# A change to a kernel

A Trainium2 kernel in Tile. Each change is traced through the code before it is run; then its result is given, and at the end why.

## The inputs

From the reference program:

~~~python
D_MODEL = 1024
BATCH = 1
SEQ = 1024
DEPTH = 1
MIX_WIDTH = D_MODEL
M_HEADS = 4
M_HEAD_DIM = (MIX_WIDTH // 2) // M_HEADS
M_WIDTH = M_HEADS * M_HEAD_DIM
CONV_WIDTH = 4
CHUNK = 64
D_HEADS = 4
D_HEAD_DIM = (MIX_WIDTH // 2) // (2 * D_HEADS)
D_WIDTH = D_HEADS * 2 * D_HEAD_DIM
Q_BLOCK = 128
P_HEADS = 8
N_KEYS = 128
N_EXPERTS = N_KEYS * N_KEYS
P_TOPK = 16
P_QUERY_DIM = 256
P_HALF = P_QUERY_DIM // 2
TOKEN_BLOCK = 128
EPS = 1e-6
NEG = -1e30
kernel_name = "hybrid_mlstm_diffattn_peer_block"
_drawn_inputs = setup_inputs
def setup_inputs(seed: int = 0) -> dict:
    key = jax.random.key(seed)
    ks = jax.random.split(key, 24)
    L, D = DEPTH, D_MODEL
    n_in = 4 * M_WIDTH + 2 * M_HEADS + 3 * D_WIDTH
    nrm = lambda k, shape, s: jax.random.normal(k, shape, jnp.float32) * s
    f_bias = jnp.linspace(3.0, 6.0, M_HEADS, dtype=jnp.float32)
    gate_b = jnp.concatenate([
        nrm(ks[7], (L, M_HEADS), 0.1),
        f_bias[None, :] + nrm(ks[8], (L, M_HEADS), 0.1)], axis=-1)
    return {
        "x": nrm(ks[0], (BATCH, SEQ, D), 1.0),
        "c": nrm(ks[1], (BATCH, D), 1.0),
        "ada_w": nrm(ks[2], (L, D, 6 * D), 0.5 * D ** -0.5),
        "ada_b": nrm(ks[3], (L, 6 * D), 0.02),
        "norm1_g": 1.0 + nrm(ks[4], (L, D), 0.02),
        "w_in": nrm(ks[5], (L, D, n_in), D ** -0.5),
        "conv_w": nrm(ks[6], (L, CONV_WIDTH, 2 * M_WIDTH), CONV_WIDTH ** -0.5),
        "conv_b": nrm(ks[9], (L, 2 * M_WIDTH), 0.02),
        "mlstm_gate_b": gate_b,
        "mlstm_norm_g": 1.0 + nrm(ks[10], (L, M_WIDTH), 0.02),
        "lambda_q1": nrm(ks[11], (L, D_HEAD_DIM), 0.1),
        "lambda_k1": nrm(ks[12], (L, D_HEAD_DIM), 0.1),
        "lambda_q2": nrm(ks[13], (L, D_HEAD_DIM), 0.1),
        "lambda_k2": nrm(ks[14], (L, D_HEAD_DIM), 0.1),
        "diff_norm_g": 1.0 + nrm(ks[15], (L, 2 * D_HEAD_DIM), 0.02),
        "w_out": nrm(ks[16], (L, MIX_WIDTH, D), MIX_WIDTH ** -0.5),
        "norm2_g": 1.0 + nrm(ks[17], (L, D), 0.02),
        "peer_w_query": nrm(ks[18], (L, D, P_HEADS * P_QUERY_DIM), D ** -0.5),
        "peer_sub_keys": nrm(ks[19], (L, P_HEADS, 2, N_KEYS, P_HALF), P_HALF ** -0.5),
        "peer_u": nrm(ks[20], (L, N_EXPERTS, D), D ** -0.5),
        "peer_v": nrm(ks[21], (L, N_EXPERTS, D), 0.1),
        "final_g": 1.0 + nrm(ks[22], (D,), 0.02),
    }
def setup_inputs(seed=0):
    import zlib
    import numpy as np
    out = dict(_drawn_inputs(seed))
    spreads = {}
    factors = {'ada_b': 3.179,
     'norm1_g': 8.0,
     'conv_b': 26.708,
     'mlstm_norm_g': 8.0,
     'lambda_q1': 3.076,
     'lambda_k1': 8.0,
     'lambda_q2': 8.0,
     'lambda_k2': 8.0,
     'diff_norm_g': 8.0,
     'norm2_g': 8.0,
     'peer_w_query': 3.554,
     'peer_sub_keys': 3.564,
     'peer_u': 3.933,
     'peer_v': 3.54,
     'final_g': 8.096}
    for name, (base, spread) in spreads.items():
        noise = np.random.default_rng([zlib.crc32(name.encode()), seed]).standard_normal(out[name].shape)
        drawn = base * np.exp(spread * noise) if base else spread * noise
        out[name] = __import__('jax').numpy.asarray(drawn.astype(out[name].dtype))
    for name, factor in factors.items():
        out[name] = (out[name] * factor).astype(out[name].dtype)
    return out
~~~

## The kernel

This version passes the check below. Parts that the changes do not touch are left out, as marked.

~~~python
import math
from contextlib import ExitStack, contextmanager
import concourse.bass as bass
import concourse.tile as tile
from concourse import mybir
from concourse._compat import with_exitstack
F32 = mybir.dt.float32
F32R = mybir.dt.float32r
F16 = mybir.dt.float16
BF16 = mybir.dt.bfloat16
I32 = mybir.dt.int32
U32 = mybir.dt.uint32
U16 = mybir.dt.uint16
AF = mybir.ActivationFunctionType
OP = mybir.AluOpType
# ... lines 16 to 18 left out
P = 128
T = 1024
D = 1024
NC = D // P
EPS = 1e-6
NEG = -1e30
HM = 4
HD = 4
PH = 8
TOPK = 16
LAM0 = 0.8 - 0.6 * math.exp(0.0)
ROWN = [TOPK // (i + 1) for i in range(TOPK)]
ROWS = [sum(ROWN[:i]) for i in range(TOPK)]
NCAND = sum(ROWN)
GROUPS = [2, 2, 2, 2]
DENSE = [2, 3, 4, 5]
GSC = 2.0 ** 14
PG, PU, PD = 100000, 200000, 300000
NBM = max(GROUPS)
# ... lines 38 to 40 left out
def kernel_body(ctx: ExitStack, tc: tile.TileContext, x, c_col, ada_w, ada_b, ada_bc, n1c,
                             w_in, conv_w, conv_b, gate_b, mngc, lq1, lk1, lq2, lk2, dngc, w_out,
                             n2c, n2r, wq, skT, pu, puT, pv, fg, out, dbg=None):
    nc = tc.nc
    pool = lambda name, bufs, **k: ctx.enter_context(tc.tile_pool(name=name, bufs=bufs, **k))
    con = pool("con", 1)
    gat = pool("gat", 1)
    psg = pool("psg", 1, space=PSUM)
    drm = pool("drm", 1, space=DRAM)
    front_ctx = ctx.enter_context(ExitStack())
    fr = front_ctx.enter_context(tc.tile_pool(name="fr", bufs=1))
    psb = front_ctx.enter_context(tc.tile_pool(name="psb", bufs=5, space=PSUM))
    pv3 = pv.rearrange("(i j) d -> i j d", j=P)
    J, JG = 4, 8
    def bank(name):
# ... lines 56 to 62 stand in the diff
    nc.vector.tensor_scalar(ident, jp, 0.0, None, op0=OP.is_equal)
    identb = con.tile([P, P], BF16, name="identb")
    nc.vector.tensor_copy(identb, ident)
    mask_lt = con.tile([P, P], BF16, name="mask_lt")
    nc.vector.tensor_scalar(mask_lt, jp, 0.0, NEG, op0=OP.is_lt, op1=OP.mult)
    mask_gt = con.tile([P, P], BF16, name="mask_gt")
    nc.vector.tensor_scalar(mask_gt, jp, 0.0, NEG, op0=OP.is_gt, op1=OP.mult)
# ... lines 70 to 77 stand in the diff
    nc.gpsimd.iota(iota16, pattern=[[1, TOPK], [0, TOPK]], base=0, channel_multiplier=0,
                   allow_small_or_imprecise_dtypes=True)
    startc = con.tile([P, TOPK, TOPK], F16, name="startc")
    rown = con.tile([P, TOPK, TOPK], F16, name="rown")
    for m in range(TOPK):
        nc.gpsimd.memset(startc[:, m], float(ROWS[m]))
        nc.gpsimd.memset(rown[:, m], float(ROWN[m - 1]) if m else 0.0)
    cc = con.tile([P, NC], F32, name="cc")
    nc.sync.dma_start(cc, c_col)
    sc = con.tile([P, NC], F32, name="sc")
    nc.scalar.activation(sc, cc, AF.Silu)
    adab = con.tile([P, 48], F32, name="adab")
    nc.sync.dma_start(adab, ada_bc)
    n1 = con.tile([P, NC], F32, name="n1")
    nc.sync.dma_start(n1, n1c)
    n2 = con.tile([P, NC], F32, name="n2")
    nc.sync.dma_start(n2, n2c)
    cw = con.tile([P, 8, 4], F32, name="cw")
    nc.sync.dma_start(cw, conv_w)
    cb_ = con.tile([P, 8], F32, name="cb_")
    nc.sync.dma_start(cb_, conv_b)
    gb = con.tile([64, 1], F32, name="gb")
# ... lines 100 to 102 left out
    mng = con.tile([P, HM + HD], F32, name="mng")
    nc.sync.dma_start(mng[:, 0:HM], mngc)
    dng = con.tile([P, 1], F32, name="dng")
    nc.sync.dma_start(dng, dngc)
    for h in range(HD):
        nc.vector.tensor_scalar(mng[:, HM + h:HM + h + 1], dng, 1.0 - LAM0, None, op0=OP.mult)
    lmb = fr.tile([P, 4, 64], F32, tag="t2", name="lmb", bufs=T2)
    for i, l in enumerate((lq1, lk1, lq2, lk2)):
        nc.sync.dma_start(lmb[:, i, :], bcast(l))
    lsum = con.tile([P, 2], F32, name="lsum")
    ljunk = fr.tile([P, 64], F32, tag="t2", name="ljunk", bufs=T2)
# ... lines 114 to 116 left out
    lexp = con.tile([P, 2], F32, name="lexp")
    nc.scalar.activation(lexp, lsum, AF.Exp)
    nlam = con.tile([P, 1], F32, name="nlam")
    nc.vector.tensor_sub(nlam, lexp[:, 1:2], lexp[:, 0:1])
    nc.vector.tensor_scalar(nlam, nlam, -LAM0, None, op0=OP.add)
# ... lines 122 to 128 stand in the diff
            if cb == 0:
                nc.vector.tensor_scalar(tmp, w, sc[:, 0:1], None, op0=OP.mult)
            else:
                nc.vector.scalar_tensor_tensor(tmp, w, sc[:, cb:cb + 1], tmp, op0=OP.mult, op1=OP.add)
            yield
        out.append(tmp)
    def mod_col(g, tmp):
        ps = gbank("ps_mod")
        for j in range(4):
            nc.tensor.matmul(ps[:, 2 * j:2 * j + 2], tmp[:, j * P:(j + 1) * P], ones[:, 0:2], start=True, stop=True)
        nc.vector.tensor_add(modc[:, g * 4:g * 4 + 4], ps[:, 0:8:2], adab[:, g * 4:g * 4 + 4])
    def mod_row(g, tmp, key, mulrow):
        ps = gbank("ps_modr")
        nc.tensor.matmul(ps[0:1], ones[:, 0:1], tmp, start=True, stop=True)
        r = fr.tile([1, 3, 512], F32, tag="t8", name="mrow", bufs=T8)
# ... lines 144 to 146 left out
        if mulrow is not None:
            nc.sync.dma_start(r[:, 2], mulrow[:, h * 512:(h + 1) * 512])
            nc.vector.scalar_tensor_tensor(r[:, 0], r[:, 0], 1.0, r[:, 2], op0=OP.add, op1=OP.mult)
        nc.sync.dma_start(rows_d[key][:, h * 512:(h + 1) * 512], r[:, 0])
    def row_tile(src, name):
        r = fr.tile([P, D], F32, tag="kv", name=name, bufs=KV)
        nc.sync.dma_start(r, bcast(src))
        return r
    B1 = modc[:, 0:8]
    A1 = con.tile([P, NC], F32, name="A1")
    B2 = modc[:, 24:32]
    A2 = con.tile([P, NC], F32, name="A2")
    def mod_first():
        for g in range(4):
            o = []
            for _ in mod_sum(g, o):
# ... lines 163 to 174 left out
    NDB = len(DENSE)
    TS = 16
    G_d = drm.tile([NDB * P // TS, P, P, TS], F32, name="G_d")
    hT_d = drm.tile([P, NC, NDB * P], F32, name="hT_d")
    x1_d = drm.tile([T, D], F32, name="x1_d")
    kd_d = drm.tile([HD, P, T], F32, name="kd_d")
    vd_d = drm.tile([T, 512], F32, name="vd_d")
    h2_d = drm.tile([T, D], F32, name="h2_d")
    Cst = fr.tile([P, HM, 129], F32, name="Cst")
    mst = con.tile([HM, 1], F32, name="mst")
    nc.vector.memset(mst, 0.0)
    hist = con.tile([P, 8, 3], F32, name="hist")
# ... lines 187 to 190 left out
    def rsqrt(r, v, t):
# ... lines 192 to 195 left out
        nc.vector.tensor_scalar(t, t, -0.5, 1.5, op0=OP.mult, op1=OP.add)
        nc.vector.tensor_mul(r, r, t)
    def rms_rstd(src, n, name):
        ms = fr.tile([P, 1], F32, tag="ms", name="ms", bufs=4)
        junk = fr.tile([P, D], BF16, tag="t2", name="junk", bufs=T2)
        nc.scalar.activation(junk[:, :n], src, AF.Square, accum_out=ms)
        nc.vector.tensor_scalar(ms, ms, 1.0 / n, EPS, op0=OP.mult, op1=OP.add)
        sq = fr.tile([P, 1], F32, tag="sq", name="sq", bufs=4)
        r = fr.tile([P, 1], F32, tag="rstd", name=name, bufs=4)
        rsqrt(r, ms, sq)
        return r
    def split(hi, lo, full):
        nc.vector.tensor_copy(hi, full)
        nc.gpsimd.tensor_tensor(lo, full, hi, op=OP.subtract)
    def to_T(rows, nb, c, scale, bias, hT, spill=None):
# ... lines 211 to 223 stand in the diff
        nc.sync.dma_start(w, src)
        ws = fr.tile([P, 2, 512], F32R, tag="ws", name="ws", bufs=WS)
        nc.scalar.activation(ws[:, 0], w, AF.Copy)
        wcnt[0] += 1
        if wcnt[0] % WSPL == 0:
# ... lines 229 to 232 left out
    def pair(ps, n):
        return ps[:, :2 * n].rearrange("p (f n) -> p f n", f=2)
    PASSES = ((0, 0), (1, 0), (0, 1))
    def proj(wsrc, col, hT, nb, mode, evac):
        n = nb * P
        m = 4 if mode == "T" else nb
        acc = [bank("ps_pj") for _ in range(2)]
        out = [acc[f // 2][:, f % 2 * n:f % 2 * n + n] for f in range(4)] if mode == "T" else acc
        for kb in range(NC):
            ws = wsplit(wsrc[kb * P:(kb + 1) * P, col:col + 512])
            next(background[0], None)
            for f in range(m):
                for i, (a, b) in enumerate(PASSES):
                    st, sp = kb == 0 and i == 0, kb == NC - 1 and i == 2
                    if mode == "T":
                        st, sp = st and f % 2 == 0, sp and f % 2 == 1
                        nc.tensor.matmul(out[f], ws[:, a, f * P:(f + 1) * P], hT[:, b, kb, :n], start=st, stop=sp)
                    else:
                        nc.tensor.matmul(out[f], hT[:, b, kb, f * P:(f + 1) * P], ws[:, a], start=st, stop=sp)
        for f in range(2):
            evac(f, acc[f])
    wg = fr.tile([P, NC, 40], F32, tag="t2", name="wg", bufs=T2)
    nc.vector.memset(wg, 0.0)
    wgs = fr.tile([P, 2, NC, 40], F32R, name="wgs")
    with nc.allow_non_contiguous_dma(reason="eight gate columns"):
        nc.sync.dma_start(wg[:, :, 0:HM], w_in[:, 2048:2052].rearrange("(kb p) j -> p kb j", p=P))
        nc.sync.dma_start(wg[:, :, 32:32 + HM], w_in[:, 2052:2056].rearrange("(kb p) j -> p kb j", p=P))
    split(wgs[:, 0], wgs[:, 1], wg)
    def mlstm_rows(hT, nb):
        n = nb * P
        ps = bank("ps_gate")
        for kb in range(NC):
            for i, (a, b) in enumerate(PASSES):
                nc.tensor.matmul(ps[0:40, :n], wgs[:, a, kb], hT[:, b, kb, :n],
                                 start=kb == 0 and i == 0, stop=kb == NC - 1 and i == 2)
        ab = fr.tile([HM, 2, NBM * P], F32, tag="gab", name="gab")
        gs = fr.tile([HM, 5, NBM * P], F32, tag="t8", name="gs", bufs=T8)
        a_, b_ = ab[:, 0, :n], ab[:, 1, :n]
        ig, z, u, e0, d = (gs[:, i, :n] for i in range(5))
        nc.scalar.activation(ig, ps[0:HM, :n], AF.Identity, bias=gb[0:HM])
        nc.scalar.activation(z, ps[32:32 + HM, :n], AF.Identity, bias=gb[32:32 + HM])
        nc.scalar.activation(u, z, AF.Abs)
        nc.scalar.activation(e0, u, AF.Exp, scale=-1.0)
        nc.scalar.activation(u, e0, AF.Identity, bias=ones[0:HM, 0:1])
        nc.vector.scalar_tensor_tensor(d, u, -1.0, e0, op0=OP.add, op1=OP.subtract)
        nc.scalar.activation(u, u, AF.Ln)
        nc.vector.scalar_tensor_tensor(z, z, 0.0, d, op0=OP.min, op1=OP.add)
        nc.vector.tensor_sub(z, z, u)
        for b in range(nb):
            s = slice(b * P, (b + 1) * P)
            nc.vector.tensor_tensor_scan(b_[:, s], sel1, z[:, s], 0.0, op0=OP.mult, op1=OP.add)
        nc.vector.tensor_sub(a_, ig, b_)
        return a_, b_
    KS = P ** -0.5
    def mlstm_chunk(first, b, a_, b_, qT, kT, v, mo, mix):
        s = slice(b * P, (b + 1) * P)
        M = fr.tile([HM, P], F32, tag="M", name="M", bufs=2)
        nc.vector.tensor_tensor_scan(M, a_[:, s], a_[:, s], mst[:, 0:1], op0=OP.max, op1=OP.max)
        R = Rst[b % 2]
        nc.vector.tensor_copy(R[0:HM], a_[:, s])
# ... lines 293 to 300 stand in the diff
        nc.vector.tensor_scalar(dg, ident[0:HM, 0:HM], dgm[:, 0:1], None, op0=OP.mult)
        nc.vector.tensor_add(mst, b_[:, b * P + P - 1:b * P + P], M[:, P - 1:P])
        ps = bank("ps_R")
        nc.tensor.transpose(ps[:, 0:P], R, ident)
        if not first:
            nc.tensor.matmul(ps[:, P:P + HM], ones[0:HM, :], dg, start=True, stop=True)
        acol = fr.tile([P, HM], F32, tag="acol", name="acol", bufs=2)
        nc.vector.tensor_copy(acol, ps[:, 0:HM])
        ex = fr.tile([P, P], F32, tag="ex", name="ex", bufs=2)
        ne = P + HM if not first else P
        nc.scalar.activation(ex[:, 0:ne - 32], ps[:, 32:ne], AF.Exp)
        inter, enm, wsc, dec = ex[:, 0:HM], ex[:, 32:32 + HM], ex[:, 64:64 + HM], ex[:, 96:96 + HM]
# ... lines 313 to 319 stand in the diff
            nc.scalar.activation(Dw[:, h * P:(h + 1) * P], pb[:, h * P:(h + 1) * P], AF.Exp, bias=acol[:, h:h + 1])
        p2 = bank("ps_sc")
        for h in range(HM):
            nc.tensor.matmul(p2[:, h * P:(h + 1) * P], kT[:, h, s], qT[:, h, s], start=True, stop=True)
        nc.vector.scalar_tensor_tensor(Dw, p2, KS, Dw, op0=OP.mult, op1=OP.mult)
        yield
        num = fr.tile([P, HM, 129], F32, tag="t2", name="num", bufs=T2)
        for hh in range(2):
# ... lines 328 to 333 left out
            else:
                p4 = bank("ps_qc")
                for j in range(2):
                    h = 2 * hh + j
                    nc.tensor.matmul(p4[:, j * 129:j * 129 + 129], qT[:, h, s], Cst[:, h, :], start=True, stop=True)
                    nc.scalar.activation(num[:, h], p4[:, j * 129:j * 129 + 129], AF.Copy, scale=inter[:, h:h + 1])
                nc.vector.tensor_add(num[:, 2 * hh:2 * hh + 2], p3[:, 0:258].rearrange("p (j e) -> p j e", j=2),
                                     num[:, 2 * hh:2 * hh + 2])
        yield
        p5 = bank("ps_kt")
        for h in range(HM):
            nc.tensor.transpose(p5[:, h * P:(h + 1) * P], kT[:, h, s], ident)
        kw = fr.tile([P, 512], F32, tag="t2", name="kw", bufs=T2)
# ... lines 347 to 349 left out
        for hh in range(2):
# ... lines 351 to 354 left out
            for j in range(2):
# ... lines 356 to 358 left out
                else:
                    nc.vector.scalar_tensor_tensor(Cst[:, h, :], Cst[:, h, :], dec[:, h:h + 1],
                                                   p6[:, j * 129:j * 129 + 129], op0=OP.mult, op1=OP.add)
        yield
# ... lines 363 to 367 left out
        hm = fr.tile([P, HM, P], F32, tag="t2", name="hm", bufs=T2)
        nc.vector.tensor_mul(hm, num[:, :, 0:128], dn[:, 1, :, None].to_broadcast([P, HM, P]))
        ms = fr.tile([P, HM], F32, tag="hms", name="hms", bufs=2)
        for h in range(HM):
            nc.vector.scalar_tensor_tensor(num[:, h, 0:128], hm[:, h], 1.0, hm[:, h], op0=OP.mult, op1=OP.mult,
                                           accum_out=ms[:, h:h + 1])
        nc.vector.tensor_scalar(ms, ms, 1.0 / P, EPS, op0=OP.mult, op1=OP.add)
# ... lines 375 to 381 stand in the diff
        pass
    def att_heads(t0, nb, dq, mix):
        ms = fr.tile([P, NBM, HD], F32, tag="ams", name="ams", bufs=1)
        units = []
        for h in range(HD):
            for b in range(nb):
                u = Unit()
                u.h, u.b, u.i, u.end = h, b, t0 + b, t0 + nb
                u.dq, u.mix, u.ms, u.first, u.units = dq, mix, ms, b == 0, units
                units.append(u)
        return units, ms
    def att_load(u):
        kT = fr.tile([P, T], F32, tag="kv", name="akT", bufs=KV)
        nc.sync.dma_start(kT[:, :u.end * P], kd_d[u.h, :, 0:u.end * P])
        vh = fr.tile([P, 8, P], F32, tag="kv", name="avh", bufs=KV)
        nc.sync.dma_start(vh[:, :u.end], vd_d[0:u.end * P, u.h * P:(u.h + 1) * P].rearrange("(s p) e -> p s e", p=P))
        for w in u.units:
            if w.h == u.h:
                w.kT, w.vh = kT, vh
    def att_S(u):
# ... lines 402 to 407 left out
        e = fr.tile([P, 2, T], F32, tag="t8", name="ae", bufs=T8)
        st = fr.tile([P, 2, 8], F32, tag="ast", name="ast", bufs=3)
        for p in range(2):
            S = []
            for j, (s0, wd) in enumerate(parts):
                ps = bank("ps_S")
                last = j == npt - 1
                nc.tensor.matmul(ps[:, :wd], u.dq[p * 64:(p + 1) * 64, h, b * P:(b + 1) * P],
# ... lines 416 to 419 left out
                S.append(ps)
# ... lines 421 to 423 left out
            for j, (s0, wd) in enumerate(parts):
                nc.scalar.activation(e[:, p, s0:s0 + wd], S[j][:, :wd], AF.Exp, scale=SCL, bias=st[:, p, 2:3],
# ... lines 426 to 430 left out
        nc.scalar.activation(e[:, 0, :w], e[:, 0, :w], AF.Copy, scale=st[:, 0, 6:7])
        nc.vector.scalar_tensor_tensor(e[:, 0, :w], e[:, 1, :w], st[:, 1, 7:8], e[:, 0, :w], op0=OP.mult, op1=OP.add)
        u.e = e
    def att_V(u):
        h, b, i, e = u.h, u.b, u.i, u.e
        po = bank("ps_o")
        for s0 in range(0, i + 1, 4):
            m = min(4, i + 1 - s0)
# ... lines 439 to 449 stand in the diff
    def att_end(nb, mix, ms):
        nc.vector.tensor_scalar(ms[:, :nb], ms[:, :nb], 1.0 / P, EPS, op0=OP.mult, op1=OP.add)
# ... lines 452 to 494 stand in the diff
                nc.vector.tensor_scalar(cv[:, :n], pre[:, f, 0:n], cw[:, g, 0:1], None, op0=OP.mult)
# ... lines 496 to 516 stand in the diff
        for k in range(len(units)):
            if k + 1 < len(units):
                att_S(units[k + 1])
            next(steps, None)
            att_V(units[k])
            if k % 2:
# ... lines 523 to 576 stand in the diff
        nc.vector.match_replace(tmp, vals[:, 0:8], src, NEG * 3e8)
        nc.vector.max(vals[:, 8:16], tmp)
        nc.vector.max_index(idx[:, 8:16], vals[:, 8:16], tmp)
    def route(sv, si, dense):
        cand = fr.tile([P, PH, NCAND], F32, tag="cand", name="cand", bufs=1)
        v4 = sv.rearrange("p (h two) k -> p h two k", two=2)
        s0, s1 = v4[:, :, 0], v4[:, :, 1]
        for i0, ni in ((0, 1), (1, 1), (2, 1), (3, 1), (4, 1), (5, 3), (8, 8)):
            w = ROWN[i0]
            dst = cand[:, :, ROWS[i0]:ROWS[i0] + ni * w].rearrange("p h (i j) -> p h i j", j=w)
            nc.vector.tensor_tensor(dst, s0[:, :, i0:i0 + ni, None].to_broadcast([P, PH, ni, w]),
                                    s1[:, :, None, 0:w].to_broadcast([P, PH, ni, w]), op=OP.add)
        fv = fr.tile([P, PH, TOPK], F32, tag="fv", name="fv", bufs=2)
        fp = fr.tile([P, PH, TOPK], U32, tag="fp", name="fp", bufs=2)
        c2 = fr.tile([P, NCAND], F32, tag="c2", name="c2", bufs=2)
        for h in range(PH):
            top16(fv[:, h], fp[:, h], cand[:, h], c2)
        KK = PH * TOPK
        pos = fr.tile([P, PH, TOPK], F16, tag="pos", name="pos", bufs=1)
        nc.vector.tensor_copy(pos, fp)
        sf = fr.tile([P, PH, TOPK], F16, tag="sf", name="sf", bufs=1)
        ds = fr.tile([P, 2, PH, TOPK], F16, tag="ds", name="ds", bufs=1)
        si4 = si.rearrange("p (h two) k -> p two h k", two=2)
        nc.vector.tensor_copy(sf, si4[:, 0])
        nc.vector.tensor_copy(ds, si4)
        nc.vector.tensor_tensor(ds[:, 0, :, 1:], sf[:, :, 1:], sf[:, :, :TOPK - 1], op=OP.subtract)
        tab = fr.tile([P, 2, PH, TOPK, TOPK], F16, tag="t8", name="tab", bufs=T8)
        big = fr.tile([P, 2, PH, TOPK, TOPK], F16, tag="t8", name="big", bufs=T8)
        for i in range(2):
            nc.scalar.activation(tab[:, i], ds[:, i, :, :, None].to_broadcast([P, PH, TOPK, TOPK]), AF.Copy)
        over = lambda c: c[:, None].to_broadcast([P, PH, TOPK, TOPK])
        each = lambda v: v[:, :, None, :].to_broadcast([P, PH, TOPK, TOPK])
        ge, pr = big[:, 0], big[:, 1]
        ii = fr.tile([P, 2, KK], F32, tag="ii", name="ii", bufs=2)
        iv = ii.rearrange("p two (h k) -> p two h k", h=PH)
        jj = fr.tile([P, PH, TOPK], F16, tag="jj", name="jj", bufs=1)
# ... lines 613 to 616 left out
        nc.vector.tensor_tensor(ge, each(pos), over(startc), op=OP.is_ge)
        nc.vector.tensor_tensor(pr, ge, tab[:, 0], op=OP.mult)
        total(iv[:, 0])
        nc.vector.tensor_tensor(pr, ge, over(rown), op=OP.mult)
        total(jj)
        nc.vector.tensor_sub(jj, pos, jj)
# ... lines 623 to 629 stand in the diff
        nc.vector.tensor_reduce(zz, g, axis=AX, op=OP.add)
# ... lines 631 to 649 stand in the diff
        pass
    def g_start(tb, ei, eT, g):
        o = Block()
        o.tb, o.ei, o.eT, o.g = tb, ei, eT, g
        return o
    def g_u(o, k):
        if k == 0:
            o.h2 = gat.tile([P, D], F32, tag="grow", name="h2r", bufs=2)
            nc.sync.dma_start(o.h2, h2_d[o.tb * P:(o.tb + 1) * P, :])
            o.z = gat.tile([P, P], F32, tag="z", name="z", bufs=2)
        u = gat.tile([P, D], F32, tag="gx", name="gu", bufs=GB)
        nc.gpsimd.indirect_dma_start(out=u, out_offset=None, in_=pu,
                                     in_offset=bass.IndirectOffsetOnAxis(ap=o.ei[:, k:k + 1], axis=0))
        nc.vector.scalar_tensor_tensor(u, u, 1.0, o.h2, op0=OP.mult, op1=OP.mult, accum_out=o.z[:, k:k + 1])
    def g_w(o):
        w = gat.tile([P, P], F32, tag="w", name="w", bufs=2)
        nc.scalar.activation(w, o.z, AF.Gelu)
        nc.vector.tensor_mul(w, w, o.g.rearrange("p h k -> p (h k)"))
        o.acc = psg.tile([P, D], F32, tag="ga", name="ga")
        nc.tensor.transpose(o.acc[:, :P], w, ident)
        o.wT = gat.tile([P, 4, 32], F32, tag="wT", name="wT", bufs=2)
        nc.scalar.activation(o.wT, o.acc[:, :P].rearrange("p (q r) -> p q r", q=4), AF.Copy)
    def g_v(o, m):
        r, q = divmod(m, 4)
        t = q * 32 + r
        vt = gat.tile([P, D], F32, tag="gx", name="gv", bufs=GB)
        nc.gpsimd.indirect_dma_start(out=vt, out_offset=None, in_=pv,
                                     in_offset=bass.IndirectOffsetOnAxis(ap=o.eT[:, t:t + 1], axis=0))
        st = strips[(r // SR) % 2]
        i = r % SR
        if i == 0 and q == 0:
            nc.vector.tensor_copy(st[:, :, 31:31 + 32 * SR:32], o.wT[:, :, r:r + SR])
# ... lines 682 to 684 left out
    def finish(tb, accs):
        tr = slice(tb * P, (tb + 1) * P)
# ... lines 687 to 690 left out
        for hf in range(2):
            sl = slice(hf * 512, hf * 512 + 512)
# ... lines 693 to 695 left out
        ms = gat.tile([P, 1], F32, tag="gms", name="gms", bufs=2)
# ... lines 697 to 717 left out
    def gates(ii, g, db):
        KK = PH * TOPK
        gs = fr.tile([P, 2, KK], F32, tag="gs", name="gs", bufs=1)
        gh = fr.tile([P, KK], F16, tag="gh", name="gh", bufs=1)
        gf = g.rearrange("p h k -> p (h k)")
        nc.vector.tensor_scalar(gh, gf, GSC, None, op0=OP.mult)
        nc.vector.tensor_copy(gs[:, 0], gh)
        nc.vector.scalar_tensor_tensor(gs[:, 1], gf, GSC, gs[:, 0], op0=OP.mult, op1=OP.subtract)
        ps = gbank("ps_gt")
        for i, src in enumerate((ii[:, 0], ii[:, 1], gs[:, 0], gs[:, 1])):
            nc.tensor.transpose(ps[:, i * P:(i + 1) * P], src, ident)
        dT = fr.tile([P, 4, P], F16, tag="dT", name="dT", bufs=2)
        nc.scalar.activation(dT, ps.rearrange("p (i t) -> p i t", i=4), AF.Copy)
        for tg in range(P // TS):
            stg = fr.tile([P, P, TS], F32, tag="stg", name="stg", bufs=1)
            for q in range(TS // 4):
                oh = fr.tile([P, 4, P, 4], F16, tag="oh", name="oh", bufs=1)
                t0 = tg * TS + q * 4
                cols = lambda i: dT[:, i:i + 2, None, t0:t0 + 4].to_broadcast([P, 2, P, 4])
                nc.vector.tensor_tensor(oh[:, 0:2], iotah[:, None].to_broadcast([P, 2, P, 4]), cols(0), op=OP.is_equal)
                nc.vector.tensor_tensor(oh[:, 2:4], oh[:, 1:2].to_broadcast([P, 2, P, 4]), cols(2), op=OP.mult)
                pg = gbank("ps_g")
                for r in range(4):
                    for i in (2, 3):
                        nc.tensor.matmul(pg[:, r * P:(r + 1) * P], oh[:, 0, :, r], oh[:, i, :, r], start=i == 2, stop=i == 3)
                nc.scalar.activation(stg[:, :, q * 4:q * 4 + 4].rearrange("p j t -> p t j"),
                                     pg.rearrange("p (t j) -> p t j", t=4), AF.Copy)
            nc.sync.dma_start(G_d[db * (P // TS) + tg], stg)
    def dense(dn, psd):
        n = NDB * P
        hT = dn.tile([P, 2, NC, n], F32R, name="dhT")
# ... lines 749 to 780 left out
        def v_step(g, dh, jj):
# ... lines 782 to 785 left out
            nc.scalar.activation(vs[:, 0], v, AF.Copy)
            nc.vector.tensor_sub(vs[:, 1], v, vs[:, 0])
            w = W[j]
            for tb in range(NDB):
                if jj == 0:
                    pacc[tb] = psd.tile([P, 512], F32, tag="dA", name="ps_dA", bufs=4)
                for i, (a, b) in enumerate(PASSES):
# ... lines 793 to 807 left out
                    v_step(g, m // J, m % J)
        for b, tb in enumerate(DENSE):
            finish(tb, [acc[:, b, 0:512], acc[:, b, 512:1024]])
    @contextmanager
    def later(offset):
# ... lines 813 to 833 stand in the diff
        with later(PD):
            dense(dn, psd)
_OUTS = [((1, 1024, 1024), 'float32')]
def _layouts(i):
    import numpy as np
    col = lambda a, n: np.ascontiguousarray(np.asarray(a).reshape(n, 128).T)
    g = lambda k: np.asarray(i[k])
    return [
# ... lines 842 to 847 left out
        ("w_in", g("w_in")[0]),
# ... lines 849 to 867 left out
def kernel(**inputs):
# ... lines 869 to 875 left out
    for name, a in _layouts(inputs):
        a = _np.ascontiguousarray(a)
        arrays[f"in_{name}_dram"] = a
        args.append(nc.dram_tensor(f"in_{name}_dram", a.shape, _mybir.dt.from_np(a.dtype), kind="ExternalInput").ap())
    outs = []
    for i, (shape, dtype) in enumerate(_OUTS):
        dt = _mybir.dt.from_np(_np.dtype(dtype))
        outs.append(nc.dram_tensor(f"out_{i}_dram", shape, dt, kind="ExternalOutput").ap())
# ... lines 884 to 887 left out
~~~

## The check

Each version is built for the chip and then run in the instruction-level simulator with its race detector on. The run must end, and the outputs must be finite and agree with the reference within bounds. A version can fail by a data race, a semaphore race, a deadlock, NaN or inf, wrong values, a read of memory that it has not written, or a refusal by the build. The simulator fills memory that was never written with NaN and refuses most reads of bytes that still belong to an earlier tile. Tile gives a tile its slot at its first write; tiles of one tag take their slots in the order in which the code first writes them, while other ready work may be reordered; a deadlock over slots is found when the kernel is built. The race detector takes semaphore waits and drains, with what follows from them, as order. Queue order serves between TensorE's matmuls and transposes, except in the row-tile case below; on another engine it does not order a compute instruction's write after an earlier compute instruction's read, whatever the distance. It also counts as data races, when nothing orders them, two engines on one PSUM bank and 32-partition quadrant, reads included; two matmuls from different row tiles of one tiling mode into one bank and quadrant; and two Pool instructions in which different Q7 cores both read or both write the same 16 partitions, the cores being counted from each operand's start partition. A wait on an engine's compute instruction covers its earlier compute instructions. Most reads of SBUF or PSUM bytes last written under another tensor's name are refused, padding included.

## Change 1, to the kernel above

~~~diff
--- before.py
+++ after.py
@@ -56,7 +56,7 @@
         return psb.tile([P, 512], F32, tag="b", name=name)
     def gbank(name):
         return psb.tile([P, 512], F32, tag="pg", name=name, bufs=1)
-    WS, WB, T2, C8, KV, T8, WSPL = 3, 7, 6, 4, 3, 2, 4
+    WS, WB, T2, C8, KV, T8, WSPL, RB = 3, 5, 7, 4, 2, 2, 4, 4
     jp = con.tile([P, P], I32, name="jp")
     nc.gpsimd.iota(jp, pattern=[[1, P]], base=0, channel_multiplier=-1)
     ident = con.tile([P, P], F32, name="ident")
@@ -70,8 +70,8 @@
     ones = con.tile([P, P], F32, name="ones")
     nc.vector.memset(ones, 1.0)
     sel1 = ones[0:HM, :]
-    sel4 = fr.tile([HM, HM, P], F32, name="sel4")
-    nc.vector.tensor_copy(sel4, ident[0:HM, 0:HM, None].to_broadcast([HM, HM, P]))
+    nid4 = con.tile([HM, HM], F32, name="nid4")
+    nc.vector.tensor_scalar(nid4, ident[0:HM, 0:HM], -1.0, None, op0=OP.mult)
     iotah = con.tile([P, P, 4], F16, name="iotah")
     nc.gpsimd.iota(iotah, pattern=[[1, P], [0, 4]], base=0, channel_multiplier=0, allow_small_or_imprecise_dtypes=True)
     iota16 = con.tile([P, TOPK, TOPK], F16, name="iota16")
@@ -122,7 +122,7 @@
     modc = con.tile([P, 48], F32, name="modc")
     rows_d = {k: drm.tile([1, D], F32, name=f"row_{k}") for k in ("g1", "g2", "a2", "b2")}
     def mod_sum(g, out):
-        tmp = fr.tile([P, 512], F32, tag="aT", name="mtmp", bufs=2)
+        tmp = fr.tile([P, 512], F32, tag="t2", name="mtmp", bufs=T2)
         for cb in range(NC):
             w = fr.tile([P, 512], F32, tag="wr", name="wmod", bufs=WB)
             nc.sync.dma_start(w, ada_w[cb * P:(cb + 1) * P, g * 512:(g + 1) * 512])
@@ -211,13 +211,14 @@
         ps = bank("ps_tr")
         n = nb * P
         for b in range(nb):
-            nc.tensor.transpose(ps[:, b * P:(b + 1) * P], rows[:, b, c * P:(c + 1) * P], ident)
+            nc.tensor.transpose(ps[:, b * P:(b + 1) * P], rows[b][:, c * P:(c + 1) * P], ident)
         full = fr.tile([P, NBM * P], F32, tag="t2", name="full", bufs=T2)
         nc.scalar.activation(full[:, :n], ps[:, :n], AF.Identity, scale=scale, bias=bias)
         nc.scalar.activation(hT[:, 0, c, :n], ps[:, :n], AF.Identity, scale=scale, bias=bias)
         nc.vector.tensor_sub(hT[:, 1, c, :n], full[:, :n], hT[:, 0, c, :n])
         if spill is not None:
-            nc.sync.dma_start(hT_d[:, c, spill:spill + n], full[:, :n])
+            to, lo, w = spill
+            nc.sync.dma_start(hT_d[:, c, to:to + w], full[:, lo:lo + w])
     wcnt = [0]
     def wsplit(src):
         w = fr.tile([P, 512], F32, tag="wr", name="wr", bufs=WB)
@@ -293,8 +294,9 @@
         nc.vector.tensor_scalar(R[32:32 + HM], M, mst[:, 0:1], -1.0, op0=OP.subtract, op1=OP.mult)
         nc.vector.scalar_tensor_tensor(R[64:64 + HM], M, -1.0, b_[:, s], op0=OP.mult, op1=OP.subtract)
         nc.vector.tensor_scalar(R[96:96 + HM], a_[:, s], M[:, P - 1:P], None, op0=OP.subtract)
-        nM = fr.tile([HM, P], F32, tag="nM", name="nM", bufs=2)
-        nc.vector.tensor_scalar(nM, M, -1.0, None, op0=OP.mult)
+        nM = fr.tile([HM, HM, P], F32, tag="t2", name="nM", bufs=T2)
+        nc.vector.tensor_tensor(nM, M[:, None, :].to_broadcast([HM, HM, P]),
+                                nid4[:, :, None].to_broadcast([HM, HM, P]), op=OP.mult)
         dgm = fr.tile([HM, HM], F32, tag="dgm", name="dgm", bufs=2)
         nc.vector.scalar_tensor_tensor(dgm[:, 0:1], M[:, P - 1:P], -1.0, mst, op0=OP.mult, op1=OP.add)
         dg = fr.tile([HM, HM], F32, tag="dg", name="dg", bufs=2)
@@ -313,7 +315,7 @@
         yield
         pb = bank("ps_bc")
         for h in range(HM):
-            nc.tensor.matmul(pb[:, h * P:(h + 1) * P], sel4[:, h, :], nM, start=True, stop=False)
+            nc.tensor.matmul(pb[:, h * P:(h + 1) * P], ones[0:HM, :], nM[:, h], start=True, stop=False)
             nc.tensor.matmul(pb[:, h * P:(h + 1) * P], identb, mask_lt, start=False, stop=True)
         Dw = fr.tile([P, 512], F32, tag="t2", name="Dw", bufs=T2)
         for h in range(HM):
@@ -375,7 +377,7 @@
         nc.scalar.activation(ms, ms, AF.Sqrt)
         nc.vector.reciprocal(ms, ms)
         for h in range(HM):
-            nc.vector.scalar_tensor_tensor(mix[:, b, h * P:(h + 1) * P], hm[:, h], ms[:, h:h + 1],
+            nc.vector.scalar_tensor_tensor(mix[b][:, h * P:(h + 1) * P], hm[:, h], ms[:, h:h + 1],
                                            mo[:, b, h * P:(h + 1) * P], op0=OP.mult, op1=OP.mult)
     SCL = 64 ** -0.5
     class Unit:
@@ -439,11 +441,11 @@
             pt = bank("ps_at")
             for j in range(m):
                 nc.tensor.transpose(pt[:, j * P:(j + 1) * P], e[:, 0, (s0 + j) * P:(s0 + j + 1) * P], ident)
-            aT = fr.tile([P, 512], F32, tag="aT", name="aT", bufs=2)
+            aT = fr.tile([P, 512], F32, tag="t2", name="aT", bufs=T2)
             nc.scalar.activation(aT[:, :m * P], pt[:, :m * P], AF.Copy)
             for j in range(m):
                 nc.tensor.matmul(po[:, :P], aT[:, j * P:(j + 1) * P], u.vh[:, s0 + j], start=s0 + j == 0, stop=s0 + j == i)
-        mv = u.mix[:, b, 512 + h * P:512 + (h + 1) * P]
+        mv = u.mix[b][:, 512 + h * P:512 + (h + 1) * P]
         nc.scalar.activation(mv, po[:, :P], AF.Copy)
         junk = fr.tile([P, P], F32, tag="ajunk", name="ajunk", bufs=1)
         nc.vector.scalar_tensor_tensor(junk, mv, 1.0, mv, op0=OP.mult, op1=OP.mult, accum_out=u.ms[:, b, h:h + 1])
@@ -452,43 +454,51 @@
         nc.scalar.activation(ms[:, :nb], ms[:, :nb], AF.Sqrt)
         nc.vector.reciprocal(ms[:, :nb], ms[:, :nb])
         for b in range(nb):
-            m = mix[:, b, 512:1024].rearrange("p (h e) -> p h e", h=HD)
+            m = mix[b][:, 512:1024].rearrange("p (h e) -> p h e", h=HD)
             nc.vector.tensor_tensor(m, m, ms[:, b, :, None].to_broadcast([P, HD, P]), op=OP.mult)
     W8 = NBM * P
-    def front(t0, nb):
-        n = nb * P
-        rows = fr.tile([P, NBM, D], F32, tag="rows", name="xn")
-        for b in range(nb):
-            nc.sync.dma_start(rows[:, b], x[(t0 + b) * P:(t0 + b + 1) * P, :])
-            r = rms_rstd(rows[:, b], D, "r1")
-            nc.vector.tensor_scalar(rows[:, b], rows[:, b], r, None, op0=OP.mult)
-        if t0 == 0:
+    class Group:
+        pass
+    def group(t0, nb):
+        o = Group()
+        o.t0, o.nb, o.n = t0, nb, nb * P
+        o.tr = [slice((t0 + b) * P, (t0 + b + 1) * P) for b in range(nb)]
+        return o
+    def front_in(o):
+        xn = [fr.tile([P, D], F32, tag="rows", name="xn", bufs=RB) for _ in range(o.nb)]
+        for b in range(o.nb):
+            nc.sync.dma_start(xn[b], x[o.tr[b], :])
+            r = rms_rstd(xn[b], D, "r1")
+            nc.vector.tensor_scalar(xn[b], xn[b], r, None, op0=OP.mult)
+        if o.t0 == 0:
             mod_first()
-        hT = fr.tile([P, 2, NC, W8], F32R, tag="hT", name="hT")
+        o.hT = fr.tile([P, 2, NC, W8], F32R, tag="hT", name="hT")
         for c in range(NC):
-            to_T(rows, nb, c, A1[:, c:c + 1], B1[:, c:c + 1], hT)
-        if t0 == 0:
+            to_T(xn, o.nb, c, A1[:, c:c + 1], B1[:, c:c + 1], o.hT)
+        if o.t0 == 0:
             background[0] = mod_rest()
-        dq = fr.tile([P, HD, W8], F32, tag="c8", name="dq", bufs=C8)
-        proj(w_in, 2056, hT, nb, "T", lambda f, ps: nc.scalar.activation(
-            dq[:, 2 * f:2 * f + 2, :n], pair(ps, n), AF.Copy))
+        n, t0 = o.n, o.t0
+        o.dq = fr.tile([P, HD, W8], F32, tag="c8", name="dq", bufs=C8)
+        proj(w_in, 2056, o.hT, o.nb, "T", lambda f, ps: nc.scalar.activation(
+            o.dq[:, 2 * f:2 * f + 2, :n], pair(ps, n), AF.Copy))
         kst = fr.tile([P, HD, W8], F32, tag="c8", name="kst", bufs=C8)
-        proj(w_in, 2568, hT, nb, "T", lambda f, ps: nc.scalar.activation(
+        proj(w_in, 2568, o.hT, o.nb, "T", lambda f, ps: nc.scalar.activation(
             kst[:, 2 * f:2 * f + 2, :n], pair(ps, n), AF.Copy))
         nc.sync.dma_start(kd_d[:, :, t0 * P:t0 * P + n].rearrange("h p t -> p h t"), kst[:, :, :n])
+    def front_proj(o):
+        n, nb, t0 = o.n, o.nb, o.t0
         vst = fr.tile([P, NBM, 512], F32, tag="c8", name="vst", bufs=C8)
-        proj(w_in, 3080, hT, nb, "R", lambda f, ps: nc.scalar.activation(vst[:, f], ps, AF.Copy))
+        proj(w_in, 3080, o.hT, nb, "R", lambda f, ps: nc.scalar.activation(vst[:, f], ps, AF.Copy))
         nc.sync.dma_start(vd_d[t0 * P:t0 * P + n, :].rearrange("(b p) e -> p b e", p=P), vst[:, :nb])
-        a_, b_ = mlstm_rows(hT, nb)
-        qk = []
+        o.a_, o.b_ = mlstm_rows(o.hT, nb)
+        o.qk = []
         for which in range(2):
             pre = fr.tile([P, 4, 3 + W8], F32, tag="c4", name="pre", bufs=2)
             nc.vector.tensor_copy(pre[:, :, 0:3], hist[:, which * 4:which * 4 + 4])
-            proj(w_in, which * 512, hT, nb, "T",
-                 lambda f, ps: nc.scalar.activation(
-                     pre[:, 2 * f:2 * f + 2, 3:3 + n], pair(ps, n), AF.Copy))
+            proj(w_in, which * 512, o.hT, nb, "T", lambda f, ps: nc.scalar.activation(
+                pre[:, 2 * f:2 * f + 2, 3:3 + n], pair(ps, n), AF.Copy))
             nc.vector.tensor_copy(hist[:, which * 4:which * 4 + 4], pre[:, :, n:n + 3])
-            o = fr.tile([P, HM, W8], F32, tag="c8", name="qk", bufs=C8)
+            q = fr.tile([P, HM, W8], F32, tag="c8", name="qk", bufs=C8)
             for f in range(4):
                 g = which * 4 + f
                 cv = fr.tile([P, W8], F32, tag="t2", name="cv", bufs=T2)
@@ -496,21 +506,23 @@
                 for i in range(1, 4):
                     nc.vector.scalar_tensor_tensor(cv[:, :n], pre[:, f, i:i + n], cw[:, g, i:i + 1], cv[:, :n],
                                                    op0=OP.mult, op1=OP.add)
-                nc.scalar.activation(o[:, f, :n], cv[:, :n], AF.Silu, bias=cb_[:, g:g + 1])
-            qk.append(o)
-        v = fr.tile([P, NBM, HM, 129], F32, tag="c4", name="v", bufs=2)
-        nc.vector.memset(v[:, :, :, 128:129], 1.0)
-        proj(w_in, 1024, hT, nb, "R", lambda f, ps: nc.scalar.activation(
-            v[:, f, :, 0:128], ps.rearrange("p (h e) -> p h e", h=HM), AF.Copy))
-        mo = fr.tile([P, NBM, 512], F32, tag="c8", name="mo", bufs=C8)
-        proj(w_in, 1536, hT, nb, "R", lambda f, ps: nc.scalar.activation(mo[:, f], ps, AF.Sigmoid))
+                nc.scalar.activation(q[:, f, :n], cv[:, :n], AF.Silu, bias=cb_[:, g:g + 1])
+            o.qk.append(q)
+        o.v = fr.tile([P, NBM, HM, 129], F32, tag="c4", name="v", bufs=2)
+        nc.vector.memset(o.v[:, :, :, 128:129], 1.0)
+        proj(w_in, 1024, o.hT, nb, "R", lambda f, ps: nc.scalar.activation(
+            o.v[:, f, :, 0:128], ps.rearrange("p (h e) -> p h e", h=HM), AF.Copy))
+        o.mo = fr.tile([P, NBM, 512], F32, tag="c8", name="mo", bufs=C8)
+        proj(w_in, 1536, o.hT, nb, "R", lambda f, ps: nc.scalar.activation(o.mo[:, f], ps, AF.Sigmoid))
         for _ in background[0]:
             pass
-        mix = fr.tile([P, NBM, D], F32, tag="rows", name="mix")
-        units, ams = att_heads(t0, nb, dq, mix)
+    def front_mix(o):
+        nb = o.nb
+        o.mix = [fr.tile([P, D], F32, tag="rows", name="mix", bufs=RB) for _ in range(nb)]
+        units, ams = att_heads(o.t0, nb, o.dq, o.mix)
         def rec():
             for b in range(nb):
-                yield from mlstm_chunk(t0 + b == 0, b, a_, b_, qk[0], qk[1], v, mo, mix)
+                yield from mlstm_chunk(o.t0 + b == 0, b, o.a_, o.b_, o.qk[0], o.qk[1], o.v, o.mo, o.mix)
                 yield
         steps = rec()
         att_S(units[0])
@@ -523,54 +535,66 @@
                 next(steps, None)
         for _ in steps:
             pass
-        att_end(nb, mix, ams)
-        mT = fr.tile([P, 2, NC, W8], F32R, tag="hT", name="mT")
+        att_end(nb, o.mix, ams)
+    def front_out(o):
+        nb = o.nb
+        mT = fr.tile([P, 2, NC, W8], F32R, tag="mT", name="mT")
         for c in range(NC):
-            to_T(mix, nb, c, mng[:, c:c + 1], 0.0, mT)
-        x1 = fr.tile([P, NBM, D], F32, tag="rows", name="x1")
+            to_T(o.mix, nb, c, mng[:, c:c + 1], 0.0, mT)
+        x1 = [fr.tile([P, D], F32, tag="rows", name="x1", bufs=RB) for _ in range(nb)]
+        o.x1 = x1
         for b in range(nb):
-            nc.sync.dma_start(x1[:, b], x[(t0 + b) * P:(t0 + b + 1) * P, :])
+            nc.sync.dma_start(x1[b], x[o.tr[b], :])
         g1 = row_tile(rows_d["g1"], "g1r")
         def y_evac(half):
             def f_(f, ps):
                 y = fr.tile([P, 512], F32, tag="t2", name="y", bufs=T2)
                 sl = slice(half * 512, half * 512 + 512)
                 nc.vector.tensor_mul(y, ps, g1[:, sl])
-                nc.gpsimd.tensor_tensor(x1[:, f, sl], x1[:, f, sl], y, op=OP.add)
+                nc.gpsimd.tensor_tensor(x1[f][:, sl], x1[f][:, sl], y, op=OP.add)
             return f_
         for half in range(2):
             proj(w_out, half * 512, mT, nb, "R", y_evac(half))
-        a2 = row_tile(rows_d["a2"], "a2r")
-        b2 = row_tile(rows_d["b2"], "b2r")
-        for b in range(nb):
-            tr = slice((t0 + b) * P, (t0 + b + 1) * P)
-            nc.sync.dma_start(x1_d[tr, :], x1[:, b])
-            r = rms_rstd(x1[:, b], D, "r2")
-            nc.vector.scalar_tensor_tensor(x1[:, b], x1[:, b], r, a2, op0=OP.mult, op1=OP.mult)
-            nc.vector.tensor_add(x1[:, b], x1[:, b], b2)
-            nc.sync.dma_start(h2_d[tr, :], x1[:, b])
-        h2T = fr.tile([P, 2, NC, W8], F32R, tag="hT", name="h2T")
+    def front_norm2(o):
+        x1 = o.x1
+        for b in range(o.nb):
+            nc.sync.dma_start(x1_d[o.tr[b], :], x1[b])
+            r = rms_rstd(x1[b], D, "r2")
+            nc.scalar.activation(x1[b], x1[b], AF.Copy, scale=r)
+        o.h2T = fr.tile([P, 2, NC, W8], F32R, tag="mT", name="h2T")
+        ds = [b for b in range(o.nb) if o.t0 + b in DENSE]
+        spill = (DENSE.index(o.t0 + ds[0]) * P, ds[0] * P, len(ds) * P) if ds else None
         for c in range(NC):
-            to_T(x1, nb, c, 1.0, 0.0, h2T, DENSE.index(t0) * P if t0 in DENSE else None)
+            to_T(x1, o.nb, c, A2[:, c:c + 1], B2[:, c:c + 1], o.h2T, spill)
+        rows = [b for b in range(o.nb) if o.t0 + b not in DENSE]
+        if rows:
+            a2 = row_tile(rows_d["a2"], "a2r")
+            b2 = row_tile(rows_d["b2"], "b2r")
+            for b in rows:
+                nc.vector.tensor_mul(x1[b], x1[b], a2)
+                nc.vector.tensor_add(x1[b], x1[b], b2)
+                nc.sync.dma_start(h2_d[o.tr[b], :], x1[b])
+    def front_keys(o):
+        n, nb = o.n, o.nb
         sv = [fr.tile([P, 16, TOPK], F32, tag="sv", name="sv", bufs=NBM) for _ in range(nb)]
         si = [fr.tile([P, 16, TOPK], U16, tag="si", name="si", bufs=NBM) for _ in range(nb)]
         for g in range(4):
             sk = fr.tile([P, 4, P], F32, tag="t2", name="sk", bufs=T2)
             nc.sync.dma_start(sk, skT[:, g * 4:g * 4 + 4, :])
-            q = fr.tile([P, 4, W8], F32, tag="c8", name="qp", bufs=C8)
-            proj(wq, g * 512, h2T, nb, "T", lambda f, ps: nc.scalar.activation(
-                q[:, 2 * f:2 * f + 2, :n], pair(ps, n), AF.Copy))
+            q = [fr.tile([P, 2, W8], F32, tag="t2", name="qp", bufs=T2) for _ in range(2)]
+            proj(wq, g * 512, o.h2T, nb, "T", lambda f, ps: nc.scalar.activation(q[f][:, :, :n], pair(ps, n), AF.Copy))
             for b in range(nb):
                 ps = bank("ps_s")
                 for f in range(4):
-                    nc.tensor.matmul(ps[:, f * P:(f + 1) * P], q[:, f, b * P:(b + 1) * P], sk[:, f], start=True, stop=True)
+                    nc.tensor.matmul(ps[:, f * P:(f + 1) * P], q[f // 2][:, f % 2, b * P:(b + 1) * P], sk[:, f],
+                                     start=True, stop=True)
                 s = fr.tile([P, 4, P], F32, tag="t2", name="s", bufs=T2)
                 nc.scalar.activation(s, ps.rearrange("p (f n) -> p f n", f=4), AF.Copy)
                 s2 = fr.tile([P, P], F32, tag="s2", name="s2", bufs=2)
                 for f in range(4):
                     hp = g * 4 + f
                     top16(sv[b][:, hp], si[b][:, hp], s[:, f], s2)
-        return [route(sv[b], si[b], t0 + b in DENSE) for b in range(nb)]
+        return [route(sv[b], si[b], o.t0 + b in DENSE) for b in range(nb)]
     def top16(vals, idx, src, tmp):
         nc.vector.max(vals[:, 0:8], src)
         nc.vector.max_index(idx[:, 0:8], vals[:, 0:8], src)
@@ -623,7 +647,7 @@
         nc.vector.tensor_tensor(pr, each(jj), over(iota16), op=OP.is_equal)
         nc.vector.tensor_tensor(pr, pr, tab[:, 1], op=OP.mult)
         total(iv[:, 1])
-        g = (fr if dense else gat).tile([P, PH, TOPK], F32, tag="g", name="g", bufs=2 if dense else 4)
+        g = (fr if dense else gat).tile([P, PH, TOPK], F32, tag="g", name="g", bufs=2 if dense else 3)
         nc.vector.tensor_tensor(g, fv, fv[:, :, 0:1].to_broadcast([P, PH, TOPK]), op=OP.subtract)
         nc.scalar.activation(g, g, AF.Exp)
         zz = fr.tile([P, PH], F32, tag="zz", name="zz", bufs=2)
@@ -631,19 +655,20 @@
         nc.vector.reciprocal(zz, zz)
         nc.vector.tensor_tensor(g, g, zz[:, :, None].to_broadcast([P, PH, TOPK]), op=OP.mult)
         return ii, g
-    SR, SL = 4, 160
+    SR = 2
+    SL = 32 + 32 * SR
     strips = [gat.tile([P, 4, SL], F32, name=f"strip{q}") for q in range(2)]
     for q in range(2):
         nc.gpsimd.memset(strips[q], 0.0)
-    GB = 4
+    GB = 3
     def indices(ii, tb):
         ef = fr.tile([P, P], F32, tag="ef", name="ef", bufs=1)
         nc.vector.scalar_tensor_tensor(ef, ii[:, 0], 128.0, ii[:, 1], op0=OP.mult, op1=OP.add)
-        ei = gat.tile([P, P], I32, tag="ei", name="ei", bufs=4)
+        ei = gat.tile([P, P], I32, tag="ei", name="ei", bufs=3)
         nc.vector.tensor_copy(ei, ef)
         ps = gbank("ps_ei")
         nc.tensor.transpose(ps[:, :P], ef, ident)
-        eT = gat.tile([P, P], I32, tag="eT", name="eT", bufs=4)
+        eT = gat.tile([P, P], I32, tag="eT", name="eT", bufs=3)
         nc.vector.tensor_copy(eT, ps[:, :P])
         return ei, eT
     class Block:
@@ -813,21 +838,28 @@
         tc.cur_priority += offset
         yield
         tc.cur_priority -= offset
-    t0 = 0
-    for nb in GROUPS:
-        rt = front(t0, nb)
+    starts = [sum(GROUPS[:i]) for i in range(len(GROUPS))]
+    gs = [group(t0, nb) for t0, nb in zip(starts, GROUPS)]
+    front_in(gs[0])
+    for k, o in enumerate(gs):
+        front_proj(o)
+        front_mix(o)
+        front_out(o)
+        if k + 1 < len(gs):
+            front_in(gs[k + 1])
+        front_norm2(o)
+        rt = front_keys(o)
         blocks = []
         for b, (ii, g) in enumerate(rt):
-            if t0 + b in DENSE:
+            if o.t0 + b in DENSE:
                 with later(PG):
-                    gates(ii, g, DENSE.index(t0 + b))
+                    gates(ii, g, DENSE.index(o.t0 + b))
             else:
-                ei, eT = indices(ii, t0 + b)
-                blocks.append(g_start(t0 + b, ei, eT, g))
+                ei, eT = indices(ii, o.t0 + b)
+                blocks.append(g_start(o.t0 + b, ei, eT, g))
         if blocks:
             with later(PU):
                 gather_stream(blocks)
-        t0 += nb
     front_ctx.close()
     with tc.tile_pool(name="dn", bufs=1, reuse_waits="tile") as dn, \
             tc.tile_pool(name="psd", bufs=1, space=PSUM, reuse_waits="tile") as psd:
~~~

### Trace

1. Hunks in order.
- Constants: WB 7→5, T2 6→7, KV 3→2, new RB=4.
- `sel4` goes from `fr`; `nid4` [4,4] comes into `con`.
- `mtmp` and `aT` leave tag `aT` for `t2`.
- `to_T` takes a list of row tiles, and `spill` becomes (to, lo, w).
- `nM` becomes [4,4,128] in `t2`, with `ones` as stationary operand.
- `mix[b]` becomes separate tiles.
- `front` is split into six parts around a `Group`. Tag `rows` has 4 slots of [P,D], and a new tag `mT` holds mT and h2T.
- norm2 is applied in `to_T` through A2/B2, and h2_d is written for non-dense rows only.
- `qp` moves from `c8` to two `t2` tiles.
- `g`, `ei`, `eT` 4→3; SR 4→2, SL 160→96; GB 4→3.
- The driver calls `front_in(gs[k + 1])` before `front_norm2(o)`.

2. `nid4` is -ident on 4 partitions. `nM[p,h,t] = M[p,t] * nid4[p,h]` equals -M[h,t] for p=h and a zero otherwise, with M finite. The matmul `ones[0:HM, :]`, `nM[:, h]` sums 4 partitions, so each output partition gets -M[h,t], which is what sel4 gave. Both VectorE inputs are in SBUF and start at partition 0, the same quadrant. K stays 4 and the output columns are unchanged, so the row tiling and bank use of `pb` are as before. Closed.

3. Slots of `rows`, RB=4. Group 0: xn in s0,s1; mix in s2,s3; x1 takes s0,s1 after xn's transposes. Then xn of group 1 needs s2,s3, freed by `to_T(o.mix, ...)` in `front_out`, which comes earlier. mix of group 1 needs s0,s1, freed by group 0's `front_norm2`, traced before `front_mix(gs[1])`. x1 of group 1 takes xn's slots. The last group repeats this without a following xn. No wait points backwards.

4. Does `front_in(k+1)` overwrite anything group k still needs?
- `hT` has one slot; its last reader is the `mo` projection in `front_proj(k)`, earlier.
- `mT` goes mT(k), h2T(k), mT(k+1), each last read before the next write (`w_out` projection, then `front_keys`).
- `c8`, 4 slots: dq, kst, vst, qkA, then qkB and mo on kst's and vst's slots once their spill DMAs end. `front_mix` holds dq, qkA, qkB and mo: exactly four. dq(1) and kst(1) come after the mix.
- `qp` no longer asks for `c8`.
- kd_d columns of group k+1 are disjoint from those group k read.
- `o.a_`, `o.b_` (tag `gab`) are rewritten only by `front_proj(k+1)`.

5. KV=2: can `att_load` deadlock? Head 0 holds kT in s0 and vh in s1. `att_S(units[2])` is traced before `att_V(units[1])`. The guard on its `att_load` is left out; taking the load to be there, kT of head 1 needs s0, freed by `att_S(units[1])`, and vh of head 1 needs s1, freed by `att_V(units[1])`, traced later. Does `att_V(units[1])` need anything from vh of head 1? It reads e of unit 1, the old vh, `t2` and `b` banks. `att_S(units[2])`, which claims banks first, needs only the new kT and e on the slot left by unit 0, so it finishes and frees its banks. Then att_V(1) runs and frees s1. No cycle, only less overlap. g1r is dead before a2r and b2r are written.

6. `t2` with 7 slots. In `front_mix` the most held is about nM or Dw, num, kw, hm and one or two aT: six at most, each freed by matmuls that need no later `t2` tile. In `front_keys`: sk, two q, one or two s: five. `mtmp` stays live across projections; it competes with `cv` and `full`, each short-lived, and `mod_rest` is drained by `for _ in background[0]` before the mix. The largest tile is num, 2064 bytes, so nM, qp and aT at 2048 set no new maximum.

7. norm2. x1·r is made by `nc.scalar.activation(x1[b], x1[b], AF.Copy, scale=r)` after the x1_d DMA reads it; Tile tracks that write-after-read. `to_T` then gives A2·x+B2 per column. Who writes A2 and `modc[:, 24:32]`? The lines of `mod_first` and `mod_rest` are left out. By ada_w's layout, groups 6 and 7 fill columns 24..31, matching `B2 = modc[:, 24:32]`, and `n2` is loaded in the same column form as `n1`; the printed lines are consistent with A2 being filled but do not show it. This stays a small risk.

8. spill: t0=2 gives (0, 0, 256) and t0=4 gives (256, 0, 256), covering the 512 columns of hT_d. Groups 0 and 6 give None. h2_d is written for blocks 0, 1, 6 and 7; `g_u` reads it only for `blocks`, which are the non-dense ones. x1's row scaling follows the transposes that read it. `dense` starts with a `dhT` tile whose load is left out; hT_d is its evident source.

9. Strips: `31:31 + 32 * SR:32` is columns 31 and 63, two columns, matching `o.wT[:, :, r:r + SR]`. The reading lines are left out. A 32-wide window at 31+32i-r runs from 1 (r=30, i=0) to 94 (r=1, i=1), inside 96, with one nonzero column each.

10. `ei`, `eT`, `g` with 3 slots: group 0 takes two, group 3 two more. The fourth waits for block 0's gathers, which depend on nothing in group 3. No cycle.

11. `q[f][:, :, :n]` matches `pair(ps, n)`, and the matmul reads `q[f // 2][:, f % 2, ...]`, heads in order. `mix[b]` uses the group-local b. The lambdas run inside `proj`, so the rebinding of `pre` and `q` is harmless.

12. Space, bytes per partition, padded to 32.
- con: about 5952, plus 1024 if the two Rst tiles (allocation left out) sit here: 6976.
- gat: strips 3072, grow 8192, gx 12288, z, w, wT 3072, g, ei, eT 4608, gms 64: 31296.
- fr, large tags: t2 14560, wr 10240, ws 12288, t8 16384, kv 8192, c8 16384, c4 8320, hT, mT, rows 49152: 135520.
- fr, rest: wgs 2560, Cst 2080, gab 2048, mLSTM, statistics and attention smalls 3424, sv, si, s2 4096, routing tiles 8512, ef 512, gs and gh 1280, dT 2048, stg 8192, oh 4096, dn about 64: 38912, so fr is 174432.

The sum is 212704, against 208 KiB = 212992, the usable size the Trainium skill's SBUF page gives approximately. Only a narrow margin remains, with a few small statistics tiles in left-out lines. The change adds 26688 and removes 23040. It fits by the printed lines, narrowly; the small cuts in GB, SR and the gather tags are the size this margin needed.

13. Weighing. No slot cycle, race or wrong index was found. The riskiest access is vh of the next head on two `kv` slots, closed by `att_V` needing only the old vh. What remains is the space margin, a build refusal if hidden small tiles exceed it, and A2's writer, out of view. The forecast is a pass.

Verdict before the run: it passes the check (chance of passing: 77 in 100).

### Result

The version passed the check.

## Why change 1 passed

A near version deadlocked:

~~~text
DeadlockException: Deadlock detected!
Tile v_7131 (needed by I-7132, InstMemset from kernel.py::512) is waiting for a slot of tag 'c4' of pool 'fr' (bufs=2); all of that tag's slots are held by pre_6795, pre_6963.
Tile xn_2314 (needed by I-2329, InstDMACopy from kernel.py::470) is waiting for a slot of tag 'rows' of pool 'fr' (bufs=3); all of that tag's slots are held by x1_2115, x1_2116, xn_2313.
Tile ws_2456 (needed by I-2457, InstActivation from kernel.py::227) is waiting for a slot of tag 'ws' (without tag= or offset=, a tile's tag is its name) of pool 'fr' (bufs=3); all of that tag's slots are held by ws_2405, ws_2422, ws_2439.
[cut]
~~~

From that version to this one:

~~~diff
--- before.py
+++ after.py
@@ -57,5 +57,5 @@
     def gbank(name):
         return psb.tile([P, 512], F32, tag="pg", name=name, bufs=1)
-    WS, WB, T2, C8, KV, T8, WSPL, RB = 3, 5, 7, 4, 2, 2, 4, 3
+    WS, WB, T2, C8, KV, T8, WSPL, RB = 3, 5, 7, 4, 2, 2, 4, 4
     jp = con.tile([P, P], I32, name="jp")
     nc.gpsimd.iota(jp, pattern=[[1, P]], base=0, channel_multiplier=-1)
@@ -648,5 +648,5 @@
         nc.vector.tensor_tensor(pr, pr, tab[:, 1], op=OP.mult)
         total(iv[:, 1])
-        g = (fr if dense else gat).tile([P, PH, TOPK], F32, tag="g", name="g", bufs=2 if dense else 4)
+        g = (fr if dense else gat).tile([P, PH, TOPK], F32, tag="g", name="g", bufs=2 if dense else 3)
         nc.vector.tensor_tensor(g, fv, fv[:, :, 0:1].to_broadcast([P, PH, TOPK]), op=OP.subtract)
         nc.scalar.activation(g, g, AF.Exp)
@@ -656,5 +656,6 @@
         nc.vector.tensor_tensor(g, g, zz[:, :, None].to_broadcast([P, PH, TOPK]), op=OP.mult)
         return ii, g
-    SR, SL = 4, 160
+    SR = 2
+    SL = 32 + 32 * SR
     strips = [gat.tile([P, 4, SL], F32, name=f"strip{q}") for q in range(2)]
     for q in range(2):
@@ -664,9 +665,9 @@
         ef = fr.tile([P, P], F32, tag="ef", name="ef", bufs=1)
         nc.vector.scalar_tensor_tensor(ef, ii[:, 0], 128.0, ii[:, 1], op0=OP.mult, op1=OP.add)
-        ei = gat.tile([P, P], I32, tag="ei", name="ei", bufs=4)
+        ei = gat.tile([P, P], I32, tag="ei", name="ei", bufs=3)
         nc.vector.tensor_copy(ei, ef)
         ps = gbank("ps_ei")
         nc.tensor.transpose(ps[:, :P], ef, ident)
-        eT = gat.tile([P, P], I32, tag="eT", name="eT", bufs=4)
+        eT = gat.tile([P, P], I32, tag="eT", name="eT", bufs=3)
         nc.vector.tensor_copy(eT, ps[:, :P])
         return ei, eT
~~~

The place most easily broken is `front_in(gs[k + 1])`, traced before `front_norm2(o)`. At that point group k's two `x1` tiles are still live, because `front_norm2` and the second `to_T` read them, and `xn = [fr.tile([P, D], F32, tag="rows", name="xn", bufs=RB) for _ in range(o.nb)]` asks for two more. Four `rows` tiles are needed at once, and RB=4 supplies exactly four; `mix` has been released by `to_T(o.mix, ...)` in `front_out`.

The near version had RB=3. Its message shows the case: `xn_2314` waits while `x1_2115`, `x1_2116` and `xn_2313` hold all three slots. That `xn` feeds the `to_T` transposes for `hT`, and the projections queue behind them. The `ws` and `c4` lines of the message are likely consequences; the message is cut, so the closing edge of the cycle is not named.

The deciding rule comes from the code and the message: tiles of a tag live together must not exceed its `bufs` when the release of one is ordered behind the write of the next. The remaining differing lines (SR, `g`, `ei`, `eT`) shrink `gat`; they free 3584 bytes per partition (2048 from the strips, 512 each from `g`, `ei` and `eT`), which likely serves to offset most of the 4096 of the fourth slot; a build without them was not run.

On a chip. No chip run of this version is shown, and a pass in the simulator leaves that open.

The trace in hindsight. Step 3 decided it: it walked the four `rows` slots and found each released before the next claim, though it did not say that three would fail. Step 6 is false where it says that each tile is "freed by matmuls that need no later `t2` tile": `num` and `hm` are last used by VectorE instructions, and `num` is released only after `hm`, a later `t2` tile, is written. Its "six at most" is an estimate, not a proven bound; the pass settles that seven slots suffice. Steps 5, 7, 8, 9 and 12 rested on left-out lines: the `att_load` guard, the writer of A2, the load of `dhT`, the strip readers and hidden small tiles. The pass settles for the simulator that A2 is written, the strips are read rightly and the space suffices.

To carry over. When a change traces the next group's loads ahead of the current group's last readers, count the tiles of each shared tag live at that point, and compare the count with `bufs`.
